# A change to a kernel

A Trainium2 kernel in raw Bass. Each change is traced through the code before it is run; then its result is given, and at the end why.

## The inputs

From the reference program:

~~~python
D_MODEL = 1024
BATCH = 1
SEQ = 256
DEPTH = 2
N_HEADS = 16
HEAD_DIM = D_MODEL // N_HEADS
Q_BLOCK = 128
POOL_WINDOWS = (2, 4, 8, 16)
N_POOL_GROUPS = len(POOL_WINDOWS)
POOL_CH = D_MODEL // N_POOL_GROUPS
N_EXPERTS = 32
N_EXPERT_GROUPS = 4
EXPERTS_PER_GROUP = N_EXPERTS // N_EXPERT_GROUPS
TOPK_GROUPS = 1
TOP_K = 2
D_FF_EXPERT = D_MODEL // 2
EXPERT_BLOCK = 256
N_MIXERS = 2
N_ATTN = (DEPTH + 1) // 2
N_POOL = DEPTH // 2
RMS_EPS = 1e-6
N_EVEN = (DEPTH + 1) // 2
N_ODD = DEPTH // 2
M_WIDTH = D_MODEL // 2
M_HEADS = 4
M_HEAD_DIM = M_WIDTH // M_HEADS
M_CONV = 4
QKV_BLOCK = 4
M_CHUNK = 64
S_WIDTH = D_MODEL // 2
S_GROUP = 16
S_GROUPS = S_WIDTH // S_GROUP
S_STATE = 64
DT_MIN = 1e-3
DT_MAX = 1e-1
IN_EVEN = 2 * M_WIDTH + S_WIDTH
MIX_EVEN = M_WIDTH + S_WIDTH
H_EXPAND = 128
H_HEADS = D_MODEL // H_EXPAND
H_WIDTH = H_HEADS * H_EXPAND
H_CHUNK = 64
IN_ODD = 4 * H_WIDTH
D_FF = -(-8 * D_MODEL // (3 * 256)) * 256
EPS = 1e-6
_drawn_inputs = setup_inputs
def setup_inputs(seed=0):
    out = dict(first_inputs(seed))
    for name, value in second_inputs(seed + 1).items():
        if name != "x":
            out[name + "_2"] = value
    return out
def setup_inputs(seed=0):
    import zlib
    import numpy as np
    out = dict(_drawn_inputs(seed))
    spreads = {}
    factors = {'ab_conv_b_2': 4.808,
     'ab_a_re_2': 200.0,
     'ab_b_glu_2': 27.221,
     'c_lb_raw_2': 7.749,
     'ab_a_im_2': 31.6,
     'ab_log_dt_2': 34.472,
     'ab_b_re_2': 43.696,
     'ab_b_im_2': 43.944,
     'ab_c_re_2': 43.12,
     'ab_c_im_2': 44.504}
    for name, (base, spread) in spreads.items():
        noise = np.random.default_rng([zlib.crc32(name.encode()), seed]).standard_normal(out[name].shape)
        drawn = base * np.exp(spread * noise) if base else spread * noise
        out[name] = __import__('jax').numpy.asarray(drawn.astype(out[name].dtype))
    for name, factor in factors.items():
        out[name] = (out[name] * factor).astype(out[name].dtype)
    return out
~~~

## The kernel

This version passes the check below. Parts that the changes do not touch are left out, as marked.

~~~python
from contextlib import ExitStack
import numpy as np
import concourse.bass as bass
from concourse import mybir
ALU = mybir.AluOpType
ACT = mybir.ActivationFunctionType
F32 = mybir.dt.float32
I32 = mybir.dt.int32
U32 = mybir.dt.uint32
AX = mybir.AxisListType
P = 128
D = 1024
S = 256
TT = S // P
KD = D // P
N_HEADS, HEAD_DIM = 16, 64
# ... lines 17 to 38 left out
def pooling_bands():
    s, t = np.arange(P)[:, None], np.arange(BAND)[None, :]
    bands = []
    for w in WINDOWS:
        inside = (s <= t) & (s > t - w)
        bands.append(inside / np.minimum(t + 1, w) - (s == t))
        bands.append((inside / w - (s == t))[:, :P])
    return np.concatenate(bands, 1)
def shape_constants():
    p = np.arange(P)[:, None]
    c = np.arange(P)[None, :]
    parts = {
        "ident": np.eye(P),
        "chunk_rows": np.arange(P)[:, None] % (P // 4) == np.arange(12),
        "ones": np.ones((P, P)),
        "upto": (p <= c),
        "before": (p < c),
        "mask_ts": np.where(c > p, NEG, 0.0),
        "mask_st": np.where(p > c, NEG, 0.0),
        "iota": np.broadcast_to(c, (P, P)),
        "bands": pooling_bands(),
        "fold": (np.arange(32)[None, :] == p % 32),
        "quads": (np.repeat(np.arange(32), 4)[None, :] == p // 4),
        "half": (np.arange(2)[None, :] == p // 64),
        "odd16": (np.arange(2)[None, :] == (p // 16) % 2),
# ... lines 64 to 69 left out
    return np.concatenate([np.asarray(a, np.float32) for a in parts.values()], 1), where
# ... lines 71 to 78 left out
        self.eng, self.sem, self.n = eng, sem, 0
# ... lines 80 to 95 left out
    def add(self, key, source, k, n, loads=1, slot=None):
# ... lines 97 to 117 left out
def build_program(nc, A, out):
    with ExitStack() as ctx:
        def sb(name, shape, dt=F32):
            return ctx.enter_context(nc.sbuf_tensor(name, shape, dt))
        def sem(name):
            return ctx.enter_context(nc.semaphore(name))
# ... lines 124 to 127 left out
        hT = sb("hT", [P, KD, S])
        arena = sb("arena", [P, 17 * 1024])
# ... lines 130 to 134 left out
        ps = ctx.enter_context(nc.psum_tensor("ps", [P, 8, 512], F32))
        def const(name, rows=P):
            at, n = CONSTANT_AT[name]
            return consts[0:rows, at:at + n]
        ident, ones = const("ident"), const("ones")
        col_at, n = {}, 0
        for name, rows in VECTORS:
            if n % P + rows > P:
                n += P - n % P
            col_at[name] = n
            n += rows
# ... lines 146 to 152 left out
        def carve(start=0, limit=TABLES):
            at = [start]
            def take(*shape, dt=F32):
                n = int(np.prod(shape))
# ... lines 157 to 172 left out
        uses = {"norm": 0, "scaled norm": 0, "turned norm": 0, "normed residual": 0}
# ... lines 174 to 197 left out
        def keep_busy(pe, count, bank):
            for _ in range(count):
                pe.matmul(ps[:, bank, 0:S], const("upto"), consts[:, 0:S], start=True, stop=True, skip_group_check=True)
        loaded = sem("loaded")
# ... lines 202 to 205 left out
        def load_vectors(eng, names):
            for name, rows in names:
# ... lines 208 to 210 left out
                eng.dma_start(vector_rows[at % P:at % P + rows, at // P, :],
                              flat.rearrange("(r n) -> r n", n=P)).then_inc(loaded, 16)
        half = len(VECTORS) // 2
        n_loads = 2 + len(VECTORS) + 4
        def start_sp(sp):
            sp.dma_start(consts[:, :], A["consts"]).then_inc(loaded, 16)
            sp.wait_ge(rows_cleared, 1)
            load_vectors(sp, VECTORS[:half])
            for layer in range(2):
                sp.dma_start(ada_b_by4[:, layer].rearrange("p (n k) -> p n k", k=4),
                             A["ada_b"][layer, 3 * D:5 * D].rearrange("(n p k) -> p n k", p=P, k=4)).then_inc(loaded, 16)
                sp.dma_start(ffn_g_by4[:, layer].rearrange("p (n k) -> p n k", k=4),
                             A["norm_ffn_g"][layer].rearrange("(n p k) -> p n k", p=P, k=4)).then_inc(loaded, 16)
        stream.append(start_sp)
        def start_act(act):
            act.dma_start(x[:, :, :], A["x"][0].rearrange("(t p) d -> p t d", p=P)).then_inc(loaded, 16)
            act.wait_ge(rows_cleared, 1)
            load_vectors(act, VECTORS[half:])
            act.wait_ge(cols_ready, 1)
            act.activation(col("c", 0, 8), col("c", 0, 8), ACT.Silu)
        def start_pe(pe):
            pe.wait_ge(loaded, 16 * n_loads)
            for j in range(3):
                pe.transpose(ps[:, 0, j * P:(j + 1) * P], vector_rows[:, j, :], ident).then_inc(rows_turned, 1)
        def start_dve(dve):
            dve.memset(vector_rows[:, :, :], 0.0).then_inc(rows_cleared, 1)
            dve.wait_ge(rows_turned, 3)
            dve.tensor_copy(cols[:, 0:VECTOR_COLS], ps[:, 0, 0:VECTOR_COLS]).then_inc(cols_ready, 1)
        stage(start_pe, start_act, start_dve)
        take = carve(TABLES, 17 * 1024)
        BT, CT = take(2, 4, P), take(2, 4, P)
        pc = take(5, S_PAIRS)
        turn_c, turn_s, turn_t = take(S_PAIRS), take(S_PAIRS), take(S_PAIRS)
        take = carve(LOW, TABLES)
        cosT, sinT = take(S_PAIRS, S), take(S_PAIRS, S)
        take = carve(LOW)
        pool_row, pool_w, pool_gain = take(D), take(KD, 256), take(D)
        take = carve(14720)
        router, router_bias = take(KD, N_EXPERTS), take(N_EXPERTS)
        router_loaded = sem("router_loaded")
        def s5_parameters():
            take = carve(9216, 11264)
            r16, par = take(8, P), take(5, P)
            take = carve(11904)
            b_in, bb = take(2, S_PAIRS, S_GROUP), take(2, S_PAIRS, S_GROUP)
            b_wide = take(2, 512)
# ... lines 257 to 266 stand in the diff
            def s5_loads(pool):
                pool.dma_start(router.rearrange("p (h k) e -> p h k e", h=2),
                               A["router_w"].rearrange("(h p k) e -> p h k e", h=2, k=4)).then_inc(router_loaded, 16)
                pool.dma_start(router_bias, A["router_bias"].partition_broadcast(P)).then_inc(router_loaded, 16)
                pool.dma_start(a_re, A["ab_a_re_2"][0].rearrange("(r g) n -> r (g n)", g=2)).then_inc(s5_loaded, 16)
                pool.dma_start(a_im, A["ab_a_im_2"][0].rearrange("(r g) n -> r (g n)", g=2)).then_inc(s5_loaded, 16)
                pool.dma_start(ldt[:, 0:2], A["ab_log_dt_2"][0].rearrange("(r g) -> r g", g=2)).then_inc(s5_loaded, 16)
                for n, name in enumerate(("ab_b_re_2", "ab_b_im_2")):
                    pool.dma_start(b_in[:, n, :, :], A[name][0].rearrange("(r g) n p -> (g n) r p", g=2)).then_inc(s5_wide_loaded, 16)
                for n, name in enumerate(("ab_c_re_2", "ab_c_im_2")):
                    pool.dma_start(c_in[:, n, :, :], A[name][0].rearrange("(c g) p n -> (g p) c n", c=4)).then_inc(s5_wide_loaded, 16)
# ... lines 278 to 284 stand in the diff
            TWO_PI = 2 * np.pi
            C1 = 6.28125
            C2 = float(np.float32(np.round((TWO_PI - C1) * 2 ** 20) / 2 ** 20))
            C3 = float(np.float32(TWO_PI - C1 - C2))
            ROUND = 1.5 * 2 ** 23
            PI_DOWN = 3.1415925
            def s5_args(dve):
                v = chain["dve"]
                v(dve.memset(par, 0.0))
                dve.wait_ge(dt_ready, 1)
                v(dve.tensor_copy(dt.rearrange("p (g n) -> p g n", g=2), ldt[:, 2:4].unsqueeze(2).to_broadcast([R, 2, S_STATE])))
                v(dve.tensor_tensor(x1, a_re, dt, ALU.mult))
                v(dve.tensor_tensor(x2, a_im, dt, ALU.mult))
                v(dve.tensor_scalar(x3, x2, 1.0 / TWO_PI, None, ALU.mult))
                v(dve.tensor_scalar(x3, x3, ROUND, None, ALU.add))
                v(dve.tensor_scalar(x3, x3, -ROUND, None, ALU.add))
                for c in (C1, C2, C3):
# ... lines 302 to 308 stand in the diff
                v(dve.tensor_tensor(x1, rowp[0], rowp[1], ALU.mult))
                v(dve.tensor_scalar(x1, x1, -1.0, None, ALU.add))
                v(dve.tensor_tensor(x2, rowp[0], rowp[2], ALU.mult))
                v(dve.tensor_tensor(x3, a_re, a_re, ALU.mult))
                v(dve.tensor_tensor(x4, a_im, a_im, ALU.mult))
                v(dve.tensor_tensor(x3, x3, x4, ALU.add))
                v(dve.reciprocal(dt, x3))
                v(dve.tensor_tensor(x3, x1, a_re, ALU.mult))
                v(dve.tensor_tensor(x4, x2, a_im, ALU.mult))
                v(dve.tensor_tensor(x3, x3, x4, ALU.add))
                v(dve.tensor_tensor(rowp[3], x3, dt, ALU.mult))
# ... lines 320 to 326 stand in the diff
                act.copy(pc[:, 4, :], ps[:, 1, 0:R])
            def s5_second(pool):
                v = chain["pool"]
                pool.wait_ge(s5_wide_loaded, 64)
                shape = [P, R, S_GROUP]
                g_re, g_im = (pc[:, n, :].unsqueeze(2).to_broadcast(shape) for n in (3, 4))
                v(pool.tensor_tensor(bb[:, 0], b_in[:, 0], g_re, ALU.mult))
                v(pool.tensor_tensor(b_tmp, b_in[:, 1], g_im, ALU.mult))
                v(pool.tensor_tensor(bb[:, 0], bb[:, 0], b_tmp, ALU.subtract))
                v(pool.tensor_tensor(bb[:, 1], b_in[:, 1], g_re, ALU.mult))
                v(pool.tensor_tensor(b_tmp, b_in[:, 0], g_im, ALU.mult))
                v(pool.tensor_tensor(bb[:, 1], bb[:, 1], b_tmp, ALU.add))
                for n in range(2):
                    wide = b_wide[:, n, :].rearrange("p (r g c) -> p r g c", r=R, g=2)
                    for g in range(2):
                        v(pool.tensor_scalar(wide[:, :, g, :], bb[:, n], const("half")[:, g:g + 1], None, ALU.mult))
                    wide = c_wide[:, n, :].rearrange("p (c g n) -> p c g n", c=4, g=2)
                    for g in range(2):
                        ins = pool.tensor_scalar(wide[:, :, g, :], c_in[:, n], const("odd16")[:, g:g + 1], 1.0 - 2.0 * n,
                                                ALU.mult, ALU.mult)
                        if n or g:
                            pass
                        v(ins) if not (n and g) else ins.then_inc(wide_ready, 1)
            def s5_matrices(act):
                act.wait_ge(turned, WIDE_TURNED)
                for n in range(2):
# ... lines 353 to 359 stand in the diff
            def s5_pe_wide(pe):
                pe.wait_ge(wide_ready, 1)
                for n in range(2):
                    for c in range(4):
                        pe.transpose(ps[:, 4 + n, c * P:(c + 1) * P], b_wide[:, n, c * P:(c + 1) * P], ident)
                        ins = pe.transpose(ps[:, 6 + n, c * P:(c + 1) * P], c_wide[:, n, c * P:(c + 1) * P], ident)
                ins.then_inc(turned, 1)
            wide_turned_at = (turned, WIDE_TURNED)
            return s5_loads, s5_act, s5_args, s5_first, s5_pe_turn, s5_columns, s5_second, s5_pe_wide, s5_matrices, wide_turned_at
        def s5_tables(pool):
            v = chain["pool"]
            R = S_PAIRS
            half_tmp = hT.rearrange("p k s -> p (k s)").rearrange("p (q s) -> p q s", q=S_PAIRS)
            v(pool.memset(cosT[:, :, 0:1], 1.0))
            v(pool.memset(sinT[:, :, 0:1], 0.0))
            v(pool.tensor_copy(turn_c, pc[:, 1, :]))
            v(pool.tensor_copy(turn_s, pc[:, 2, :]))
            m = 1
            while m < S:
                shape = [P, R, m]
                c, s = (a.unsqueeze(2).to_broadcast(shape) for a in (turn_c, turn_s))
                co, si, tmp = cosT[:, :, 0:m], sinT[:, :, 0:m], half_tmp[:, :, 0:m]
                v(pool.tensor_tensor(tmp, si, s, ALU.mult))
                v(pool.tensor_tensor(cosT[:, :, m:2 * m], co, c, ALU.mult))
                v(pool.tensor_tensor(cosT[:, :, m:2 * m], cosT[:, :, m:2 * m], tmp, ALU.subtract))
                v(pool.tensor_tensor(tmp, co, s, ALU.mult))
                v(pool.tensor_tensor(sinT[:, :, m:2 * m], si, c, ALU.mult))
                v(pool.tensor_tensor(sinT[:, :, m:2 * m], sinT[:, :, m:2 * m], tmp, ALU.add))
                m *= 2
# ... lines 389 to 423 left out
        def condition_dve(dve, layer, third, pair, acc, parts=PARTS):
# ... lines 425 to 428 left out
            for k, half in parts:
                c, cs = col("c", 2 * pair + k), slice(1024 * half, 1024 * half + 1024)
# ... lines 431 to 450 left out
        def condition_turn(pe, count, n0, n1):
            pe.wait_ge(mod_rows_copied, count)
            for j in range(4):
                ins = pe.matmul(ps[:, COND, 12 * j:12 * j + n1 - n0], mod_rows[:, j * P:(j + 1) * P],
                                const("chunk_rows")[:, n0:n1], start=True, stop=True)
            if n1 == 12:
                for j in range(4):
                    ins = pe.matmul(ps[:, COND, 64 + 4 * j:64 + 4 * (j + 1)], mod_rows.rearrange("q (p k) -> q k p", k=4)[:, j, :],
                                    const("chunk_rows")[:, 6:10], start=True, stop=True)
# ... lines 460 to 494 left out
        norm_signals = [sem(f"norm_{n}") for n in ("summed", "meaned", "rooted", "scaled", "turned")]
# ... lines 496 to 500 left out
        class norm_steps:
            def __init__(self, scale_cols=None, shift_cols=None, turn=True, by4=False, x_at=None, bank=4, scaled=True):
                self.scale_cols, self.shift_cols, self.by4, self.x_at, self.bank = scale_cols, shift_cols, by4, x_at, bank
                self.u, self.turns = TT * uses["norm"], 4 * uses["turned norm"]
                self.scaled = TT * uses["scaled norm"]
                uses["norm"] += 1
                uses["turned norm"] += turn
# ... lines 508 to 511 left out
            def turned_to(self, k, t):
                on_dve = k in self.BY_DVE
                at = (self.BY_DVE if on_dve else self.BY_ACT).index(k) * P
                return hT[:, k, t * P:(t + 1) * P], ps[:, self.bank + 2 * t + on_dve, at:at + P]
# ... lines 516 to 597 left out
        def attention():
# ... lines 599 to 602 left out
            queue = iter(BY_DVE)
            for c in range(6):
                ring.add(("attn_in", c), columns(w_in, 512 * c, 512), KD, 512)
                for _ in range(AFTER[c]):
                    add_condition_dve(*next(queue))
                if c == 3:
                    ring.add(("attn_f",), columns(w_in, 3 * D, N_HEADS), KD, N_HEADS)
            for n in range(4, 12):
                add_condition(1, *divmod(n, 4))
            acc = [xn.rearrange("p t d -> p (t d)"), gates.rearrange("p t d -> p (t d)")]
            for c in range(2):
                ring.add(("attn_out", c), columns(w_o, 512 * c, 512), KD, 512)
            stream.append(stream_units(n0, len(ring.units)))
            take = carve(1024)
            qkT = take(16, S)
            v_tok = take(TT, D)
            oT = take(KD, S)
            probs = take(2, 2, S)
            probsT = take(2, 512)
            lf = take(TT, N_HEADS)
            F = take(TT, N_HEADS)
            t1, t2, t3 = take(TT, N_HEADS), take(TT, N_HEADS), take(TT, N_HEADS)
            fbias = take(N_HEADS)
            nFT = take(S)
            mx, top, nb, rs, ri = (take(16, 2) for _ in range(5))
            p_ready, p_taken = sem("attn_proj_ready"), sem("attn_proj_taken")
            bias_loaded = sem("attn_bias_loaded")
            BANKS = 7
            F_TILE, SUM_BANK, TURN_BANK, ROW_BANK = 16, 0, 1, 4
# ... lines 632 to 637 stand in the diff
                before = [m for m in range(n) if bank_of(m) == bank]
                if before:
                    pe.wait_ge(p_taken, before[-1] + 1)
            def gate_sums_pe(pe):
                bank_free(pe, SUM_BANK)
                pe.wait_ge(gate_rows, 1)
                pe.matmul(ps[:, SUM_BANK, 0:16], const("upto"), lf[:, 0, :], start=True, stop=True)
                pe.matmul(ps[:, SUM_BANK, 16:32], ones, lf[:, 0, :], start=True, stop=False)
                pe.matmul(ps[:, SUM_BANK, 16:32], const("upto"), lf[:, 1, :], start=False, stop=True).then_inc(gate_sums, 1)
            def gate_turn_pe(pe):
                pe.wait_ge(gate_rows, 2)
                for t in range(TT):
                    ins = pe.transpose(ps[0:N_HEADS, SUM_BANK, 256 + t * P:256 + (t + 1) * P], F[:, t, :], ident)
                ins.then_inc(gate_sums, 1)
            def values_pe(pe, n, w, t, ks):
                if ks[0] == 0:
                    bank_free(pe, bank_of(n), n)
                for k in ks:
                    ins = pe.matmul(ps[:, bank_of(n), :], hT[:, k, t * P:(t + 1) * P], w[:, k, :],
                                    start=(k == 0), stop=(k == KD - 1))
                if ks[-1] == KD - 1:
                    ins.then_inc(p_ready, 1)
            def proj_pe(pe):
                for c in range(4):
                    w = ring.take(pe, ("attn_in", c))
                    for j in range(4):
                        n = 4 * c + j
                        bank_free(pe, bank_of(n), n)
                        for k in range(KD):
                            ins = pe.matmul(ps[:, bank_of(n), 0:S], w[:, k, j * P:(j + 1) * P], hT[:, k, :],
                                            start=(k == 0), stop=(k == KD - 1))
                        ins.then_inc(p_ready, 1)
                    release(pe, 1 + AFTER[c])
                    if c == 2:
# ... lines 672 to 685 stand in the diff
                w = ring.take(pe, ("attn_in", 5))
                values_pe(pe, 19, w, 0, range(4))
                condition_rows_summed(pe, 8, 2, acc[1], False, True)
                condition_summed(pe)
                values_pe(pe, 19, w, 0, range(4, KD))
                gate_turn_pe(pe)
                condition_turn(pe, 2, 4, 12)
                bank_free(pe, TURN_BANK)
                bank_free(pe, TURN_BANK + 1)
                s5_pe_turn(pe)
                values_pe(pe, 20, w, 1, range(4))
                bank_free(pe, ROW_BANK)
                bank_free(pe, ROW_BANK + 1)
                pe.wait_ge(mod_ready, 2)
                gate_row(pe, 0, 0, ROW_BANK)
                values_pe(pe, 20, w, 1, range(4, KD))
                release(pe, 1 + AFTER[5])
            def proj_dve(dve):
                v = chain["dve"]
                def keys(n):
                    dve.wait_ge(p_ready, n + 1)
                    dve.tensor_copy(qkT[:, n, :], ps[:, bank_of(n), 0:S]).then_inc(p_taken, 1)
                def values(n):
                    c, t = divmod(n - F_TILE - 1, 2)
                    dve.wait_ge(p_ready, n + 1)
                    dve.tensor_copy(v_tok[:, t, c * 512:(c + 1) * 512], ps[:, bank_of(n), :]).then_inc(p_taken, 1)
                def condition_unit(m):
                    condition_dve(dve, *BY_DVE[m], acc[BY_DVE[m][1] == 2])
# ... lines 714 to 719 stand in the diff
                        condition_unit(n // 2)
                    if n == 6:
# ... lines 722 to 730 stand in the diff
                condition_unit(7)
                dve.wait_ge(b, 1)
                v(dve.tensor_scalar(t1, t1, 0.0, None, ALU.min))
                dve.tensor_tensor(lf, t1, t2, ALU.subtract).then_inc(gate_rows, 1)
                values(17)
                dve.wait_ge(acc_summed, 1)
                condition_unit(8)
                values(18)
                dve.wait_ge(gate_sums, 1)
                dve.tensor_copy(F, ps[:, SUM_BANK, 0:32].rearrange("p (t h) -> p t h", t=TT)).then_inc(gate_rows, 1)
                condition_rows(dve, 2)
                condition_unit(9)
                dve.wait_ge(gate_sums, 2)
                dve.tensor_scalar(nFT[0:N_HEADS, :], ps[0:N_HEADS, SUM_BANK, 256:512], -8.0, None, ALU.mult)
                values(19)
                condition_finish(dve, 2, 0, 4, 12)
                condition_unit(10)
                condition_unit(11)
                values(20)
            def proj_act(act):
                act.dma_start(fbias, A["attn_f_bias"].partition_broadcast(P).rearrange("p a h -> p (a h)")).then_inc(bias_loaded, 16)
                s5_act(act)
                act.wait_ge(p_taken, F_TILE + 1)
                act.activation(t3, t2, ACT.Exp).then_inc(a, 1)
                act.wait_ge(a, 1)
                act.activation(t2, t3, ACT.Ln, bias=1.0).then_inc(b, 1)
                s5_columns(act)
                take_gate_row(act, 1, gates[:, 0, :], ROW_BANK)
            stage(proj_pe, proj_act, proj_dve, s5_loads)
            scored, biased, exped, normed = sem("attn_scored"), sem("attn_biased"), sem("attn_exped"), sem("attn_normed")
            turned, copied, mixed, stored = sem("attn_turned"), sem("attn_copied"), sem("attn_mixed"), sem("attn_stored")
            N = 16
            def scores(pe, i):
# ... lines 764 to 767 left out
                for j in range(2):
                    rows = slice(64 * j, 64 * j + 64)
                    bank = ps[:, 2 * (i % 2) + j, :]
                    o = bank[:, 0:keys]
                    pe.matmul(o, qkT[rows, pair, qt * P:(qt + 1) * P], qkT[rows, 8 + pair, 0:keys], start=True, stop=False)
                    h = 2 * pair + j
                    pe.matmul(o, ident[:, h:h + 1].to_broadcast([P, P]), nFT[:, 0:keys], start=False, stop=False)
                    ins = pe.matmul(bank[:, qt * P:keys], ident, const("mask_ts"), start=False, stop=True)
                ins.then_inc(scored, 1)
            def weigh(pe, i):
# ... lines 778 to 785 left out
                ins.then_inc(turned, 1)
            def mix(pe, i):
# ... lines 788 to 791 left out
                for j in range(2):
                    h = 2 * pair + j
                    for kt in range(qt + 1):
                        m = j * (qt + 1) + kt
                        ins = pe.matmul(ps[64 * j:64 * j + 64, 6, 0:P], v_tok[:, kt, h * 64:(h + 1) * 64],
                                        probsT[:, i % 2, m * P:(m + 1) * P], start=(kt == 0), stop=(kt == qt))
# ... lines 798 to 827 left out
            def heads_act(act):
                for i in range(N):
# ... lines 830 to 832 left out
                    if i >= 2:
                        act.wait_ge(turned, i - 1)
# ... lines 835 to 837 left out
            def heads_dve(dve, after):
                v = chain["dve"]
                for i in range(N + 3):
# ... lines 841 to 859 left out
                    if 2 <= i < N + 2:
                        m = i - 2
                        n = 2 * (m // 8 + 1) * P
                        dve.wait_ge(turned, m + 1)
                        if m >= 2:
                            dve.wait_ge(mixed, m - 1)
                        dve.tensor_copy(probsT[:, m % 2, 0:n], ps[:, 4 + m % 2, 0:n]).then_inc(copied, 1)
# ... lines 867 to 873 left out
                for t in range(TT):
                    for c in range(2):
                        half = slice(512 * c, 512 * c + 512)
# ... lines 877 to 888 left out
        quad_w = const("bands")[:, 768:816].rearrange("p (n c e) -> p n c e", n=3, c=4)
        w_if = const("bands")[:, 816:912].rearrange("p (k n) -> p k n", k=12)
        b_if = const("bands")[:, 912:920]
# ... lines 892 to 897 left out
        def experts(layer, lead):
            lead_pe, lead_act, lead_dve, lead_pool, x_at = lead
            norm = norm_steps(gain[:, layer, 1, :], mod[:, layer, 3, :], by4=True, x_at=x_at)
            turns = uses["turned norm"]
            G, H = gain[:, layer, 1, :], mod[:, layer, 3, :]
            rows = ((2, 0, 1, gates[:, 1, :]), (3, 1, 0, pool_row)) if layer == 0 else ((4, 1, 1, gates[:, 1, :]),)
# ... lines 904 to 937 left out
            spare = take(768) if layer == 0 else const("bands")[:, 0:768]
# ... lines 939 to 951 left out
            def gate_rows_pe(pe):
                for count, of, g, _ in rows:
# ... lines 954 to 957 left out
            def gate_rows_act(act):
                for count, _, _, row in rows:
# ... lines 960 to 966 left out
            def route_pe(pe):
                pe.wait_ge(router_loaded, 32)
                wait_h(pe, turns)
                for r in range(2):
                    for g in range(4):
                        ins = pe.matmul(ps[32 * g:32 * g + 32, 0, 0:S], router[:, 4 * r + g, :], hT[:, 4 * r + g, :],
# ... lines 973 to 975 left out
                for t in range(TT):
                    ins = pe.matmul(ps[:, 1, t * 32:(t + 1) * 32], by_part[:, t * P:(t + 1) * P], const("fold"),
# ... lines 978 to 983 left out
                pe.matmul(ps[:, 1, 0:32], const("before"), member[:, 0, :], start=True, stop=True)
                pe.matmul(ps[:, 1, 32:64], ones, member[:, 0, :], start=True, stop=False)
                pe.matmul(ps[:, 1, 32:64], const("before"), member[:, 1, :], start=False, stop=True)
                pe.matmul(ps[:, 1, 64:96], ones, member[:, 0, :], start=True, stop=False)
                pe.matmul(ps[:, 1, 64:96], ones, member[:, 1, :], start=False, stop=True).then_inc(ranked, 1)
            def route_dve(dve):
                v = chain["dve"]
                iota_e = const("iota")[:, 0:N_EXPERTS]
# ... lines 992 to 1011 left out
                v(dve.tensor_tensor(group_mask, const("iota")[:, 0:4].unsqueeze(1).to_broadcast([P, TT, N_GROUPS]),
# ... lines 1013 to 1032 left out
                v(dve.tensor_scalar(far, rank_of, SLOTS - 0.5, float(2 * N_EXPERTS * P), ALU.is_ge, ALU.mult))
                v(dve.scalar_tensor_tensor(out=dest, in0=chosen_f, scalar=float(SLOTS), in1=rank_of, op0=ALU.mult, op1=ALU.add))
# ... lines 1035 to 1044 left out
            def table_dve(dve):
                v = chain["dve"]
                iota_e = const("iota")[:, 0:N_EXPERTS]
                one_block, two_blocks = float(SLOTS), float(2 * SLOTS)
                last = float(P * FIRST_QUADS)
# ... lines 1050 to 1053 left out
                v(dve.tensor_scalar(so_far, so_far, float(QUAD), None, ALU.min))
# ... lines 1055 to 1075 left out
                v(dve.tensor_scalar(lives, lives, -ROUND, float(P), ALU.add, ALU.mult))
                v(dve.tensor_scalar(tmp_e, place, QUAD * (FIRST_QUADS - 1) - 0.5, lives, ALU.is_ge, ALU.mult))
                v(dve.tensor_scalar(at_start, place, QUAD * (WIDE_QUAD + 1) - 0.5, float(P), ALU.is_ge, ALU.mult))
# ... lines 1079 to 1083 left out
                v(dve.scalar_tensor_tensor(out=past_two, in0=tmp_e, scalar=-float(P), in1=wide, op0=ALU.add, op1=ALU.mult))
# ... lines 1085 to 1097 left out
                v(dve.tensor_tensor(ended, const("iota")[:, 0:MORE].unsqueeze(2).to_broadcast(shape),
                                    more_end.unsqueeze(1).to_broadcast(shape), ALU.is_ge))
                v(dve.tensor_reduce(block_expert, ended, AX.X, ALU.add))
                v(dve.tensor_scalar(table[:, 0, :], block_expert, float(N_EXPERTS - 1), None, ALU.min))
                v(dve.tensor_scalar(quad_live, block_expert.rearrange("p (q j) -> p q j", j=QUAD)[:, :, 0],
                                    float(N_EXPERTS), None, ALU.is_lt))
                dve.tensor_scalar(table[:, 1, :], block_expert, float(N_EXPERTS), None, ALU.is_lt).then_inc(table_ready, 1)
# ... lines 1105 to 1109 left out
            free_halves.insert(2 + layer, hT.rearrange("p k s -> p (k s)"))
# ... lines 1111 to 1124 left out
            def load_experts(sp):
                def half(u, j, expert, slot):
# ... lines 1127 to 1129 left out
                    rows = slice((phase % 2) * k * P, (phase % 2 + 1) * k * P)
                    at = slice(expert, expert + 1) if isinstance(expert, int) else bass.ds(expert, 1)
                    source = w[at, rows, :].rearrange("a (p k) n -> p (a k) n", p=P)
# ... lines 1133 to 1215 left out
            def quads_pe(pe):
# ... lines 1217 to 1234 left out
                def up(i, u0, phase, tokens, bank, ready, freed=weights_used, one=None):
                    halves = [w.rearrange("p (k n) -> p k n", k=4) for h in range(2) for w in unit(i, u0 + 2 * phase + h, freed or one or weights_used)]
                    for k in range(4):
                        for j in range(QUAD):
                            c = slice(SLOTS * j, SLOTS * j + SLOTS)
# ... lines 1240 to 1255 left out
                def down(i, phase, tokens, banks, freed=weights_used, one=None):
                    halves = [w.rearrange("p (k n) -> p k n", k=2) for h in range(2) for w in unit(i, 8 + 2 * phase + h, freed or one or weights_used)]
                    for half, bank in enumerate(banks):
                        for k in range(2):
                            for j in range(QUAD):
                                c = slice(SLOTS * j, SLOTS * j + SLOTS)
# ... lines 1262 to 1270 left out
                def combine(b, weights, values, opens=False, freed=weights_used):
                    if opens:
                        pe.wait_ge(gates_taken, rows[-1][0])
# ... lines 1274 to 1375 left out
            def quads_dve(dve):
                shape = [P, TT, P]
                slot = const("iota").unsqueeze(1).to_broadcast(shape)
# ... lines 1379 to 1402 left out
                def next_pick(b):
                    count = 4 + 5 * b
                    step(dve.tensor_scalar(dest, dest, float(-P), None, ALU.add), count + 1)
# ... lines 1406 to 1421 left out
                def take_y(b, to, banks, first_y=False):
                    if first_y:
                        dve.wait_ge(gates_taken, rows[0][0])
# ... lines 1425 to 1476 left out
            def all_pool(pool):
                if lead_pool is not None:
                    lead_pool(pool)
                pool.wait_ge(gates_taken, rows[-1][0])
# ... lines 1481 to 1503 left out
        def add_from_psum(dve):
            for t in range(TT):
                for half in range(2):
                    cols_ = slice(512 * half, 512 * half + 512)
                    ins = dve.tensor_tensor(x[:, t, cols_], x[:, t, cols_], ps[:, 2 * half + t, :], ALU.add)
                ins.then_inc(x_ready, 1)
        def pooling():
# ... lines 1511 to 1513 left out
            def channel(k):
                return hT[:, k, :], ps[:, 4 + k // 2, (k % 2) * S:(k % 2 + 1) * S], scale_cols[:, k:k + 1]
            def pe_(pe):
                keep_busy(pe, 10, 4)
                pe.wait_ge(norm_signals[3], norm.scaled + TT)
                for k in range(KD):
                    o = ps[:, 4 + k // 2, (k % 2) * S:(k % 2 + 1) * S]
                    at = (k // 2) * (BAND + P)
                    first, later = const("bands")[:, at:at + BAND], const("bands")[:, at + BAND:at + BAND + P]
# ... lines 1523 to 1528 left out
                for t in range(TT):
                    for g in range(4):
                        pe.wait_ge(*((pooled_act, 2 * (g // 2) + 2) if g % 2 else (pooled_dve, 2 * (g // 2) + 2)))
                        for k in range(2):
                            ins = pe.matmul(ps[:, 2 * (g // 2) + t, (g % 2) * 256:(g % 2 + 1) * 256],
                                            hT[:, 2 * g + k, t * P:(t + 1) * P], pool_w[:, 2 * g + k, :],
# ... lines 1535 to 1545 left out
            def dve_(dve, after):
# ... lines 1547 to 1553 left out
                for t in range(TT):
                    dve.wait_ge(pool_y, t + 1)
                    for half in range(2):
                        cols_ = slice(512 * half, 512 * half + 512)
# ... lines 1558 to 1590 left out
        residual_signals = [sem(f"residual_{n}") for n in (
            "gain_loaded", "summed", "meaned", "rooted", "scaled", "turned")]
        def load_gain(act, n, gain_row):
            act.dma_start(gates[:, (n + 1) % 2, :], gain_row.partition_broadcast(P)).then_inc(residual_signals[0], 16)
        def residual_norm(ready, n, scale_cols, ahead=None, source=None, between=None):
            gain_loaded, summed, meaned, rooted, scaled, turned = residual_signals
# ... lines 1597 to 1601 left out
            if scale_cols is not None:
                turns = uses["turned norm"]
                uses["turned norm"] += 1
            halves = [slice(512 * half, 512 * half + 512) for half in range(2)]
# ... lines 1606 to 1611 left out
            def turned_to(k, t):
                bank, o = (4 + k // 2, (k % 2) * S) if t == 0 else (4 + k // 2 % 2, (k % 2 + 2 * (k // 4)) * P)
                return hT[:, k, t * P:(t + 1) * P], ps[:, bank, o:o + P]
            def act_tile(act, t):
# ... lines 1616 to 1628 left out
                for k in (2, 3, 6, 7):
                    act.wait_ge(turned, 2 * (u + t) + (1 if t else k // 4 + 1))
                    o, i = turned_to(k, t)
                    act.activation(o, i, ACT.Identity, scale=scale_cols[:, k:k + 1]).then_inc(h_act if t else h_first, 1)
            def dve_tile(dve, t):
# ... lines 1634 to 1658 left out
                for k in (0, 1, 4, 5):
                    dve.wait_ge(turned, 2 * (u + t) + (2 if t else k // 4 + 1))
                    o, i = turned_to(k, t)
                    dve.tensor_scalar(o, i, scale_cols[:, k:k + 1], None, ALU.mult).then_inc(h_dve if t else h_first, 1)
            def pe_tile(pe, t):
# ... lines 1664 to 1669 left out
                for i, k in enumerate((2, 3, 6, 7, 0, 1, 4, 5) if t else range(KD)):
                    _, o = turned_to(k, t)
                    ins = pe.transpose(o, xn[:, t, k * P:(k + 1) * P], ident)
                    if i % 4 == 3:
                        ins.then_inc(turned, 1)
# ... lines 1675 to 1701 left out
        def up_ahead(pe):
            weights = [ring.take(pe, (name, 0)) for name in ("w1", "w3")]
            ring.next -= 2
            for f in range(F_AHEAD):
                for i, w in enumerate(weights):
                    for k in range(KD):
                        pe.matmul(ps[:, NEXT_BANKS[f], i * S:i * S + P], w[:, k, f * P:(f + 1) * P], hT[:, k, 0:P],
                                  start=(k == 0), stop=(k == KD - 1))
        def c_ahead(pe):
            w = ring.take(pe, ("c_in", 2))
            ring.next -= 1
            for j in range(C_AHEAD):
                for k in range(KD):
                    pe.matmul(ps[:, NEXT_BANKS[j], 0:P], w[:, k, j * P:(j + 1) * P], hT[:, k, 0:P],
                              start=(k == 0), stop=(k == KD - 1))
        def feed_forward(layer, scale_cols, ahead=None):
            w1, w3, w2 = A["ffn_w1_2"][layer], A["ffn_w3_2"][layer], A["ffn_w2_2"][layer]
            FT = F_FF // P
            chunks = [(c, min(512, F_FF - c)) for c in range(0, F_FF, 512)]
            rows = [(r, min(4, FT - r)) for r in range(0, FT, 4)]
# ... lines 1722 to 1725 left out
            for r, n in rows:
# ... lines 1727 to 1761 left out
            SUMS += [("w2", i) for i in range(1, len(rows))]
# ... lines 1763 to 1773 left out
            def d_parts(v):
                n = rows[v][1] // 2
# ... lines 1776 to 1792 left out
            def pe_(pe):
                h11, h12, h21, h22 = (hT[:, 4 * a:4 * a + 4, b * P:(b + 1) * P] for a in range(2) for b in range(2))
                a, b = ring.take(pe, ("w1", 0)), ring.take(pe, ("w3", 0))
                for f in range(PLAIN):
                    s0 = P if f < F_AHEAD else 0
                    for i, w in enumerate((a, b)):
                        for k in range(KD):
                            ins = pe.matmul(ps[:, NEXT_BANKS[f], i * S + s0:(i + 1) * S], w[:, k, f * P:(f + 1) * P],
                                            hT[:, k, s0:S], start=(k == 0), stop=(k == KD - 1))
                    ins.then_inc(part_ready, 1)
                pe.drain().then_inc(weights_used, 2)
                def fast_pair(g, w, n, j):
                    s2, s3, s4 = w_parts(g)
                    even, odd = slice(j * P, j * P + P), slice(n // 2 + j * P, n // 2 + j * P + P)
# ... lines 1807 to 1838 left out
                def down(v, w, product):
                    r, n = rows[v]
                    half = n // 2
                    d1, d2, d4 = d_parts(v)
                    for j in range(half):
# ... lines 1844 to 1853 left out
                        last = v == len(rows) - 1 and j == half - 1
# ... lines 1855 to 1857 left out
                for v in range(len(rows) - LAST):
                    w = ring.take(pe, ("w2", rows[v][0]))
# ... lines 1860 to 1867 left out
                for v in range(len(rows) - LAST, len(rows)):
                    units.append((v, ring.take(pe, ("w2", rows[v][0]))))
# ... lines 1870 to 1895 left out
            def dve_(dve):
                v = chain["dve"]
                def sum_h():
                    h11, h12, h21, h22 = (hT[:, 4 * a:4 * a + 4, b * P:(b + 1) * P] for a in range(2) for b in range(2))
# ... lines 1900 to 1903 left out
                def sum_w(g):
# ... lines 1905 to 1911 left out
                    even, odd = slice(j * P, j * P + P), slice(n // 2 + j * P, n // 2 + j * P + P)
# ... lines 1913 to 1943 left out
                def sum_a(i):
                    r, n = rows[i]
                    half = n // 2
                    even, odd, pairs = slice(r, r + half), slice(r + half, r + n), slice(r // 2, r // 2 + half)
# ... lines 1948 to 1952 left out
                def sum_w2(i):
                    r, n = rows[i]
# ... lines 1955 to 1988 left out
                for i in range(1, len(rows)):
# ... lines 1990 to 2001 left out
        def mixer_ab():
# ... lines 2003 to 2018 left out
            t1, t2, t3, b_tok, a_tok, m_tok = (take(TT, 4) for _ in range(6))
# ... lines 2020 to 2028 left out
            mixT = hT
            W = 3 * P
            flat_h = hT.rearrange("p k s -> p (k s)")
# ... lines 2032 to 2047 left out
            bu_ready, bu_taken, x_ready, y_ready, y_taken, g_done, glu_ready, sig_ready = (
                sem("s5_" + n) for n in ("bu_ready", "bu_taken", "x_ready", "y_ready", "y_taken", "gelu_done", "glu_ready",
# ... lines 2050 to 2054 left out
            def all_pe(pe):
# ... lines 2056 to 2061 left out
                def project(w, j, n, ks=range(KD)):
                    o = open_tile(n) if ks[0] == 0 else bank(n)
                    for k in ks:
                        ins = pe.matmul(o[:, 0:S], w[:, k, j * P:(j + 1) * P], hT[:, k, :], start=(k == 0), stop=(k == KD - 1))
                    if k == KD - 1:
                        ins.then_inc(tile_ready, 1)
                def states(c):
# ... lines 2069 to 2071 left out
                    for q in range(4):
                        rows = slice(32 * q, 32 * q + 32)
                        for n in range(2):
                            ins = pe.matmul(ps[:, q, n * S:(n + 1) * S], BT[rows, n, c, :], usT[rows, c, :], start=True, stop=True)
# ... lines 2076 to 2085 left out
                def scores(h):
# ... lines 2087 to 2096 left out
                    pe.matmul(lg[:, 0:P], ident, const("mask_st"), start=False, stop=True)
                    pe.matmul(lg[:, S:W], head, m_rows[:, P:S], start=True, stop=False)
                    pe.matmul(lg[:, S:W], ident, const("mask_st"), start=False, stop=True).then_inc(qk_ready, 1)
# ... lines 2100 to 2155 left out
                pe.matmul(ps[:, 6, 0:4], const("upto"), t1[:, 0, :], start=True, stop=True)
                pe.matmul(ps[:, 6, 4:8], ones, t1[:, 0, :], start=True, stop=False)
                pe.matmul(ps[:, 6, 4:8], const("upto"), t1[:, 1, :], start=False, stop=True).then_inc(gate_part, 1)
# ... lines 2159 to 2197 left out
            def all_act(act):
# ... lines 2199 to 2230 left out
                for h in range(4):
# ... lines 2232 to 2237 left out
                    if h == 0:
                        act.wait_ge(forget_step, FLOOR)
                        act.activation(m_tok, t1, ACT.Exp, scale=-1.0).then_inc(exp_ready, 1)
# ... lines 2241 to 2254 left out
            def all_dve(dve):
# ... lines 2256 to 2301 left out
                def forget():
# ... lines 2303 to 2306 left out
                    v(dve.tensor_scalar(t1, f, 0.0, None, ALU.min))
                def log_forget():
                    dve.wait_ge(ln_ready, 2)
                    dve.tensor_tensor(t1, t1, t2, ALU.subtract).then_inc(forget_step, 1)
# ... lines 2311 to 2320 left out
                def floor():
                    dve.wait_ge(gate_part, M_TURNED)
                    dve.tensor_tensor(t1, b_tok, ps[:, 6, 0:2 * P].rearrange("p (t h) -> p t h", t=TT)[:, :, 0:4],
# ... lines 2324 to 2371 left out
                for n in range(3):
                    shape = [P, 4, 32, 4]
                    ins = dve.tensor_tensor(spread[:, n, :, :].rearrange("p c (n e) -> p c n e", e=4),
                                            const("quads").rearrange("p (a n) -> p a n", a=1).rearrange("p a (n e) -> p a n e", e=4).to_broadcast(shape),
# ... lines 2376 to 2434 left out
        def mixer_c():
# ... lines 2436 to 2465 left out
            def proj_pe(pe):
                n = 0
                for c in UNIT_ORDER:
                    w = ring.take(pe, ("c_in", c))
                    if c in (4, 5):
                        for t in range(TT):
                            wait_bank(pe, n)
                            for k in range(KD):
                                ins = pe.matmul(ps[:, NEXT_BANKS[n % 8], :], hT[:, k, t * P:(t + 1) * P], w[:, k, :],
# ... lines 2475 to 2477 left out
                    else:
                        for j in range(4):
                            wait_bank(pe, n)
                            s0 = P if n < C_AHEAD else 0
                            for k in range(KD):
                                ins = pe.matmul(ps[:, NEXT_BANKS[n % 8], s0:S], w[:, k, j * P:(j + 1) * P], hT[:, k, s0:S],
# ... lines 2484 to 2489 left out
            def proj_act(act):
# ... lines 2491 to 2502 left out
                for half in range(2):
                    hs = slice(4 * half, 4 * half + 4)
# ... lines 2505 to 2576 left out
            mask = const("bits_chunk").bitcast(U32)
# ... lines 2578 to 2581 left out
            def heads_pe(pe):
                def first(h):
# ... lines 2584 to 2591 left out
                    for t in range(TT):
                        cols_ = slice(t * P, t * P + P)
                        ins = pe.matmul(ps[:, 2 + h % 2, cols_], e_state[:, h, cols_], e_intra[:, h, cols_], start=True, stop=True)
                    ins.then_inc(s_ready, 1)
                def update(h):
                    head = slice(h * P, (h + 1) * P)
# ... lines 2598 to 2600 left out
                    for c, (bank, at) in enumerate(((4, 0), (5, 0), (4, P))):
                        rows = slice(64 * (c % 2), 64 * (c % 2) + 64)
                        ins = pe.matmul(ps[:, bank, at:at + P], k_tok[rows, h % 2, c // 2, :], v_tok[rows, c // 2, head],
                                        start=True, stop=True)
                    ins.then_inc(u_ready, 1)
                def output(h):
                    head = slice(h * P, (h + 1) * P)
# ... lines 2608 to 2682 left out
            def heads_dve(dve):
# ... lines 2684 to 2692 left out
                def gated(h):
                    dve.wait_ge(oT_ready, h + 1)
                    dve.tensor_tensor(hT[:, h, :], ps[:, 2 + h % 2, S:2 * S], gT[:, h, :], ALU.mult).then_inc(oT_taken, 1)
# ... lines 2696 to 2726 left out
            project_out("c_out", hT, 2, col("norm_g_2", 48, 8), up_ahead)
# ... lines 2728 to 2782 left out
def kernel(**inputs):
# ... lines 2784 to 2787 left out
    for name in INPUTS:
        a = np.ascontiguousarray(inputs[name])
# ... lines 2790 to 2797 left out
~~~

## The check

Each version is built for the chip and then run in the instruction-level simulator with its race detector on. The run must end, and the outputs must be finite and agree with the reference within bounds. A version can fail by a data race, a semaphore race, a deadlock, NaN or inf, wrong values, a read of memory that it has not written, or a refusal by the build. The simulator fills memory that was never written with NaN and refuses most reads of bytes that still belong to an earlier tile. The race detector takes semaphore waits and drains, with what follows from them, as order. Queue order serves between TensorE's matmuls and transposes, except in the row-tile case below; on another engine it does not order a compute instruction's write after an earlier compute instruction's read, whatever the distance. It also counts as data races, when nothing orders them, two engines on one PSUM bank and 32-partition quadrant, reads included; two matmuls from different row tiles of one tiling mode into one bank and quadrant; and two Pool instructions in which different Q7 cores both read or both write the same 16 partitions, the cores being counted from each operand's start partition. A wait on an engine's compute instruction covers its earlier compute instructions. Most reads of SBUF or PSUM bytes last written under another tensor's name are refused, padding included.

## Change 1, to the kernel above

~~~diff
--- before.py
+++ after.py
@@ -257,10 +257,11 @@
             c_wide = BT.rearrange("p n c s -> p n (c s)")
             c_in = take(2, 4, S_STATE)
             b_tmp = take(S_PAIRS, S_GROUP)
-            (s5_loaded, s5_wide_loaded, dt_ready, args_ready, sc_ready, par_ready, wide_ready, turned) = (
-                sem("s5_" + n) for n in ("loaded", "wide_loaded", "dt_ready", "args_ready", "sc_ready", "par_ready",
+            (s5_loaded, s5_wide_loaded, dt_ready, par_step, sc_ready, wide_ready, turned) = (
+                sem("s5_" + n) for n in ("loaded", "wide_loaded", "dt_ready", "par_step", "sc_ready",
                                          "wide_ready", "turned"))
             PAR_TURNED, WIDE_TURNED = 1, 2
+            ARGS, COMPLETE = 1, 2
             R = S_PAIRS
             a_re, a_im, ldt, dt, x1, x2, x3, x4 = (r16[0:R, n, :] for n in range(8))
             rowp = [par[0:R, n, :] for n in range(5)]
@@ -278,7 +279,7 @@
             def s5_act(act):
                 act.wait_ge(s5_loaded, 48)
                 act.activation(ldt[:, 2:4], ldt[:, 0:2], ACT.Exp).then_inc(dt_ready, 1)
-                act.wait_ge(args_ready, 1)
+                act.wait_ge(par_step, ARGS)
                 act.activation(rowp[0], x1, ACT.Exp)
                 act.activation(rowp[2], x2, ACT.Sin)
                 act.activation(rowp[1], x3, ACT.Sin).then_inc(sc_ready, 1)
@@ -302,7 +303,7 @@
                     v(dve.scalar_tensor_tensor(out=x2, in0=x3, scalar=-c, in1=x2, op0=ALU.mult, op1=ALU.add))
                 v(dve.tensor_scalar(x2, x2, PI_DOWN, -PI_DOWN, ALU.min, ALU.max))
                 v(dve.scalar_tensor_tensor(out=x3, in0=x2, scalar=-1.0, in1=x2, op0=ALU.mult, op1=ALU.max))
-                dve.tensor_scalar(x3, x3, -1.0, float(np.pi / 2), ALU.mult, ALU.add).then_inc(args_ready, 1)
+                dve.tensor_scalar(x3, x3, -1.0, float(np.pi / 2), ALU.mult, ALU.add).then_inc(par_step, 1)
             def s5_first(dve):
                 v = chain["dve"]
                 dve.wait_ge(sc_ready, 1)
@@ -320,7 +321,7 @@
                 v(dve.tensor_tensor(x3, x2, a_re, ALU.mult))
                 v(dve.tensor_tensor(x4, x1, a_im, ALU.mult))
                 v(dve.tensor_tensor(x3, x3, x4, ALU.subtract))
-                dve.tensor_tensor(rowp[4], x3, dt, ALU.mult).then_inc(par_ready, 1)
+                dve.tensor_tensor(rowp[4], x3, dt, ALU.mult).then_inc(par_step, 1)
             def s5_columns(act):
                 act.wait_ge(turned, PAR_TURNED)
                 act.copy(pc[:, 0:4, :], ps[:, 2, :].rearrange("p (n c) -> p n c", n=4)[:, :, 0:R])
@@ -353,7 +354,7 @@
                     act.copy(BT[:, n], ps[:, 4 + n, :].rearrange("p (c n) -> p c n", c=4)).then_inc(s5_copied, 1)
                     act.copy(CT[:, n], ps[:, 6 + n, :].rearrange("p (c n) -> p c n", c=4)).then_inc(s5_copied, 1)
             def s5_pe_turn(pe):
-                pe.wait_ge(par_ready, 1)
+                pe.wait_ge(par_step, COMPLETE)
                 for n in range(5):
                     ins = pe.transpose(ps[:, 2 - n // 4, (n % 4) * P:(n % 4 + 1) * P], par[:, n, :], ident)
                 ins.then_inc(turned, 1)
@@ -632,6 +633,8 @@
             V_BANKS = (3, 6, 3, 6)
             a, b = log_sigmoid_signals
             gate_rows, gate_sums = sem("attn_gate_rows"), sem("attn_gate_sums")
+            f_parts = sem("attn_f_parts")
+            f_part = probsT[:, 0, 0:S]
             def bank_of(n):
                 return n % BANKS if n <= F_TILE else V_BANKS[n - F_TILE - 1]
             def bank_free(pe, bank, n=F_TILE + 1):
@@ -672,14 +675,20 @@
                         condition_rows_summed(pe, 4, 1, acc[0], True, False)
                 w = ring.take(pe, ("attn_f",))
                 bank_free(pe, bank_of(F_TILE), F_TILE)
-                for t in range(TT):
-                    for k in range(KD):
-                        ins = pe.matmul(ps[:, bank_of(F_TILE), t * 16:(t + 1) * 16], hT[:, k, t * P:(t + 1) * P], w[:, k, :],
-                                        start=(k == 0), stop=(k == KD - 1))
-                ins.then_inc(p_ready, 1)
+                for r in range(2):
+                    for g in range(4):
+                        ins = pe.matmul(ps[32 * g:32 * g + N_HEADS, bank_of(F_TILE), 0:S], w[:, 4 * r + g, :],
+                                        hT[:, 4 * r + g, :], start=(r == 0), stop=(r == 1))
+                ins.then_inc(f_parts, 1)
                 release(pe)
                 w = ring.take(pe, ("attn_in", 4))
-                values_pe(pe, 17, w, 0, range(KD))
+                values_pe(pe, 17, w, 0, range(4))
+                pe.wait_ge(f_parts, 2)
+                for t in range(TT):
+                    ins = pe.matmul(ps[:, bank_of(F_TILE), 256 + t * 32:256 + (t + 1) * 32], f_part[:, t * P:(t + 1) * P],
+                                    const("fold"), start=True, stop=True)
+                ins.then_inc(p_ready, 1)
+                values_pe(pe, 17, w, 0, range(4, KD))
                 values_pe(pe, 18, w, 1, range(KD))
                 release(pe, 1 + AFTER[4])
                 gate_sums_pe(pe)
@@ -714,6 +723,7 @@
                 v(dve.memset(spread_one, 0.0))
                 v(dve.memset(spread_one[:, WIDE - 1:WIDE], 1.0))
                 dve.memset(nFT, 0.0)
+                dve.memset(f_part, 0.0)
                 for n in range(16):
                     keys(n)
                     if n % 2 and n < 14:
@@ -722,9 +732,14 @@
                         s5_args(dve)
                     if n == 12:
                         s5_first(dve)
+                dve.wait_ge(f_parts, 1)
+                for g in range(4):
+                    rows = slice(32 * g, 32 * g + N_HEADS)
+                    ins = dve.tensor_copy(f_part[rows, :], ps[rows, bank_of(F_TILE), 0:S])
+                ins.then_inc(f_parts, 1)
                 dve.wait_ge(p_ready, F_TILE + 1)
                 dve.wait_ge(bias_loaded, 16)
-                v(dve.tensor_tensor(t1, ps[:, bank_of(F_TILE), 0:32].rearrange("p (t h) -> p t h", t=TT),
+                v(dve.tensor_tensor(t1, ps[:, bank_of(F_TILE), 256:320].rearrange("p (t h) -> p t h", t=TT)[:, :, 0:N_HEADS],
                                     fbias.unsqueeze(1).to_broadcast([P, TT, N_HEADS]), ALU.add))
                 v(dve.tensor_scalar(t2, t1, -1.0, None, ALU.mult))
                 dve.tensor_tensor(t2, t1, t2, ALU.min).then_inc(p_taken, 1)
~~~

### Trace

1. The hunks in order:
- 257-266: `args_ready` and `par_ready` merge into `par_step`, with ARGS=1 and COMPLETE=2.
- `s5_act` waits for ARGS.
- `s5_args` increments `par_step`.
- `s5_first` increments `par_step`.
- `s5_pe_turn` waits for COMPLETE.
- attention setup: new semaphore `f_parts`, and new view `f_part = probsT[:, 0, 0:S]`.
- `proj_pe`: the gate projection becomes eight matmuls into four quadrants of `bank_of(16)`, then two fold matmuls placed inside unit 17.
- `proj_dve` start: a memset of `f_part`.
- `proj_dve` after the keys: four copies from PSUM into `f_part`, and the `t1` read moves to columns 256:320.

2. Can a wait on `par_step` be met by the wrong increment? DVE makes both. The first ends `s5_args`. The second ends `s5_first`, which opens with `dve.wait_ge(sc_ready, 1)`. ACT raises `sc_ready` only after `act.wait_ge(par_step, ARGS)`. The value is therefore 1 while ACT waits, and 2 only comes later. PE waits for 2. Closed.

3. `f_parts` goes 0 to 1 by PE after the eight matmuls, and 1 to 2 by DVE, which first waits for 1. PE then waits for 2. Each value has one maker in one order. No race.

4. Is there a deadlock? Bank 16%7 = 2; its earlier tiles are 2 and 9, so PE waits `p_taken >= 10`, reached by keys(9). Unit 17 uses bank 3, whose earlier tiles are 3 and 10, so `p_taken >= 11`. DVE passes keys(15) with `p_ready` 16, waits `f_parts` 1, copies, and raises 2. PE has by then issued k=0..3 of unit 17, folds, and raises `p_ready` to 17. The rest of unit 17 raises 18. DVE waits for F_TILE+1 = 17, then `values(17)` for 18. The count order is unchanged and nothing waits in a circle.

5. Quadrant matmuls: `w[:, 4*r+g, :]` is [128,16] and `hT[:, 4*r+g, :]` is [128,256]. The outputs start at partitions 0, 32, 64, 96, 16 rows each, 256 columns. K is 128 in all, so there are only column tiles and no row tiles. With r outer, each quadrant sees start at r=0 and accumulation at r=1. The Trainium skill's PSUM page says the bits are cleared per bank and quadrant, so the start of g=1 does not touch g=0. k = 4r+g covers 0..7 once. The accumulation is right.

6. Bank 2 between PE and DVE: the copies read rows 32g..32g+16, columns 0:256. The fold matmuls write the same bank only after `pe.wait_ge(f_parts, 2)`, raised by the last of the four copies, and a wait covers the earlier ones. The `t1` read waits for `p_ready` 17, which the last fold matmul raises. Later `bank_free(pe, TURN_BANK + 1)` requires `p_taken` 17, raised after `t1` has been read. No collision.

7. Fold shape: lhsT `f_part[:, t*P:(t+1)*P]` is [128,128], rhs "fold" is [128,32] with ones where column == p % 32. Output is 32 columns per token tile, 256:288 and 288:320. The slice `[:, :, 0:N_HEADS]` takes heads 0..15. Partitions 32g+16..32g+31 feed only columns 16..31, but must be finite. The product is the gate projection if `f_part` holds what is intended.

8. Who else uses the bytes of `f_part`? Adding the carve in attention from 1024 (fp32 words):
- qkT 4096 gives 1024..5120
- v_tok 2048 to 7168
- oT 2048 to 9216
- probs 1024 to 10240
- probsT 1024 to 11264

So `f_part` is words 10240..10496. In `s5_parameters`, `take = carve(9216, 11264)`: r16 is 8*128 = 1024, 9216..10240, and `par` is 5*128 = 640, 10240..10880. Hence `f_part` is exactly `par[:, 0, :]` and `par[:, 1, :]`, that is `rowp[0]` and `rowp[1]`.

9. Is `par` live when `f_part` is used? The early memset of `f_part` precedes `v(dve.memset(par, 0.0))` in `s5_args` and harms nothing. ACT then writes `rowp[0]` (Exp of x1) and `rowp[1]` (Sin of x3, the cosine). `s5_first` runs at n == 12 and reads both. After keys(15) the four copies write `f_part`. `s5_pe_turn` stands in `proj_pe` after `gate_turn_pe`, far behind unit 17, and transposes `par[:, n, :]` for n 0..4. Between the copies and that transpose no printed line restores `rowp[0]` or `rowp[1]`. The live parameters are overwritten.

10. Is this a race instead? ACT's writes to `rowp` are followed by `sc_ready`, on which DVE waits before `s5_first`. DVE's reads of `rowp[0]` and `rowp[1]` go through `v(...)`; the body of that chain is left out, but its dependent instructions rely on it. The early memset precedes increments of `p_taken` that PE waits for (10) before it raises `f_parts` to 1, so it too is ordered. PE's transpose follows its own wait for `f_parts` 2. The accesses are ordered; only the content is lost. The bytes are all in the arena and written (the memset of `par`), so no unwritten read arises. Rows 32g+16..32g+31 are zero from that memset, since S5 writes only rows 0:R with R = 16 pairs. The gate itself therefore comes out right.

11. What follows: `s5_columns` copies `pc[:, 0:4, :]` from the transposes. `pc[:, 0]`, which should be the decay exp(a_re*dt), becomes a partial gate projection (256 channels) of tokens 0..127. `pc[:, 1]`, which should be a cosine, becomes that of tokens 128..255. `pc[:, 2]` keeps its sine. `s5_tables` copies `pc[:, 1]` to `turn_c` and `pc[:, 2]` to `turn_s`, then doubles m from 1 to 128: at each trip `cosT[:, :, m:2*m]` is a complex product. For a unit turn the magnitude stays 1. With a false c, position s has magnitude |z|^s, where |z|^2 = c^2 + s^2, up to s = 255. The squaring of the turn itself is in left-out lines, but the printed recurrence needs it.

12. Finite or not? fp32 overflows at e^88.7, so |z| above about 1.42 overflows at power 255. Over 128*16 = 2048 entries of a normed projection quarter, with a spread of about half if the gate weights are scaled by fan-in, the largest c is near 1.7, and a sine near 1 reaches the bound with a c near 1. Overflow then gives inf, and a difference of infinities gives NaN. A false decay above 1 would also grow where the recurrence applies it. The weight spread is not printed, so finite wrong values remain possible.

13. The semaphore merge and the quadrant projection hold. The first fault is certain on every schedule: `f_part` overwrites `par[:, 0:2, :]` before `s5_pe_turn`. It should show as overflow in the rotation tables or the state, with inf or NaN on the way. The weaker alternative is finite, wrong outputs.

Verdict before the run: it produces NaN or inf (chance of passing: 3 in 100).

### Result

The version produced NaN or inf.

~~~text
NonfiniteError: arena has 628 nonfinite elements, 0.23956298828125%
~~~

## Trying a fix

Steps 8 and 9 found this fault. The message's 628 elements at 0.23956298828125% imply 262144 elements, 128 x 2048, which fits a `[P, R, m]` operand at m = 128. `f_part` needs words outside `par` (10240..10880); `probsT[:, 1, S:2 * S]` is 11008..11264.

~~~diff
--- before.py
+++ after.py
@@ -635,5 +635,5 @@
             gate_rows, gate_sums = sem("attn_gate_rows"), sem("attn_gate_sums")
             f_parts = sem("attn_f_parts")
-            f_part = probsT[:, 0, 0:S]
+            f_part = probsT[:, 1, S:2 * S]
             def bank_of(n):
                 return n % BANKS if n <= F_TILE else V_BANKS[n - F_TILE - 1]
~~~

The new view ends at the 11264 limit of the S5 carve, beyond `par` and below `lf`, so both the memset and the copies leave the parameters intact. Its padding rows are still zeroed by the early memset. The heads write `probsT` only later, after `p_ready` 17 has covered the fold's reads. What remains is a left-out user of those words, or a fault in the quadrant matmuls that the first one hid; both look unlikely. Chance of passing: 88 in 100.

The patched version passed the check.

The run confirms that `probsT[:, 1, S:2 * S]` is free when the gate parts need it and, with the rest of the change kept, that the whole passes; the patched version was not run on a chip. It cures the fault, adds no wait and gives up no part of the change. No run tested the semaphore merge, the quadrants or the fold alone. `oT[:, 0, :]`, words 7168 to 7424, might serve too, but it was not run, and left-out lines may use those words.

## Why change 1 failed

The rule is the code's own arena arithmetic: two carves that cover the same words share them, whatever names they give, and the later write wins. Here `s5_parameters` starts `carve(9216, 11264)` inside the span of attention's `carve(1024)`.

Before the change the gate projection was accumulated in PSUM and read from there straight into `t1`, with no scratch between. `probsT` was first written in the heads stage, after `s5_pe_turn` had read `par`. The accesses are ordered, so a chip would also turn wrong parameters and compute wrong numbers.

The trace in hindsight. The cause was reached as well as the outcome. Steps 8 and 9 decided it, and they hold. Step 12 guessed the projection's spread ("the largest c is near 1.7"), and step 11 placed the squaring of the turn in left-out lines, so the way to the overflow stays likely rather than shown. The result settles step 12's doubt between overflow and finite wrong values. The patched version's pass supports steps 2 to 7, since it keeps the semaphore merge, the quadrants and the fold.

To carry over. When a change borrows scratch from a tensor carved out of a shared arena, add up the word ranges of every other carve over that span and check that none is live from the first borrowed write until the borrower's last read, even where every access is ordered.
